# A change to a kernel

A Trainium2 kernel in raw Bass. Each change is traced through the code before it is run; then its result is given, and at the end why.

## The inputs

From the reference program:

~~~python
D_MODEL = 1024
BATCH = 1
SEQ = 128
DEPTH = 2
DEC_BATCH = 1
DEC_SEQ = 128
PAST_LEN = 128
F32 = jnp.float32
GRID_W = 64
HEAD_DIM = 64
HEADS_PER_GROUP = D_MODEL // (4 * HEAD_DIM)
MIX_WIDTH = 4 * HEADS_PER_GROUP * HEAD_DIM
WIN_HEADS = HEADS_PER_GROUP
WIN_KV_HEADS = WIN_HEADS // 2
WINDOW = 128
BLOCK = 128
DIFF_HEADS = HEADS_PER_GROUP
DIFF_HALF = HEAD_DIM // 2
MLA_HEADS = HEADS_PER_GROUP
MLA_Q_RANK = 3 * D_MODEL // 16
MLA_KV_RANK = D_MODEL // 8
MLA_NOPE = HEAD_DIM
MLA_ROPE = HEAD_DIM // 2
MLA_VDIM = HEAD_DIM
NA_HEADS = HEADS_PER_GROUP
NA_ROWS = 8
NA_COLS = 16
D_FF = ((8 * D_MODEL // 3 + 127) // 128) * 128
N_EXPERTS = 8
TOP_K = 2
D_FF_EXPERT = 7 * D_MODEL // 2
ROPE_THETA = 10000.0
EPS = 1e-6
NEG_INF = -1e30
DENSE_KEY_LIMIT = 2048
Q_BLOCK = 128
IN_WIDTH = sum(IN_SIZES)
kernel_name = 'hybrid_diffusion_parallel_heads_step'
~~~

The reference program's inputs, by name, type and shape:

~~~text
x_prompt: float32 [1, 128, 1024]
x_sample: float32 [1, 128, 1024]
cache_win_k: float32 [1, 2, 2, 128, 64]
cache_win_v: float32 [1, 2, 2, 128, 64]
cache_diff_k: float32 [1, 2, 4, 128, 64]
cache_diff_v: float32 [1, 2, 4, 128, 64]
cache_mla_ckv: float32 [1, 2, 128, 128]
cache_mla_kpe: float32 [1, 2, 128, 32]
cache_na_k: float32 [1, 2, 4, 128, 64]
cache_na_v: float32 [1, 2, 4, 128, 64]
c: float32 [1, 1024]
c_ctx: float32 [1024]
w_ada: float32 [2, 1024, 6144]
b_ada: float32 [2, 6144]
norm_mix_pre: float32 [2, 1024]
norm_mix_post: float32 [2, 1024]
norm_ffn_pre: float32 [2, 1024]
norm_ffn_post: float32 [2, 1024]
w_in: float32 [2, 1024, 2400]
w_o: float32 [2, 1024, 1024]
win_sink: float32 [2, 4]
diff_lq1: float32 [2, 32]
diff_lk1: float32 [2, 32]
diff_lq2: float32 [2, 32]
diff_lk2: float32 [2, 32]
diff_subln: float32 [2, 64]
mla_q_norm: float32 [2, 192]
mla_kv_norm: float32 [2, 128]
mla_wuq: float32 [2, 192, 384]
mla_wukv: float32 [2, 128, 512]
na_rpb: float32 [2, 4, 15, 31]
ffn_w_gate: float32 [1, 1024, 2816]
ffn_w_up: float32 [1, 1024, 2816]
ffn_w_down: float32 [1, 2816, 1024]
moe_router: float32 [1, 1024, 8]
moe_w_gate: float32 [1, 8, 1024, 3584]
moe_w_up: float32 [1, 8, 1024, 3584]
moe_w_down: float32 [1, 8, 3584, 1024]
~~~

## The kernel

This version passes the check below. Parts that the changes do not touch are left out, as marked.

~~~python
import math
from contextlib import ExitStack
import numpy as np
import concourse.bass as bass
from concourse import mybir
F32 = mybir.dt.float32
F32R = mybir.dt.float32r
I32 = mybir.dt.int32
ALU = mybir.AluOpType
ACT = mybir.ActivationFunctionType
AX = mybir.AxisListType.X
P = 128
D = 1024
KT = D // P
# ... lines 15 to 19 left out
RPB_R, RPB_C = 15, 31
IN_W = 2400
FF = 2816
NE = 8
FE = 3584
QR = 192
UNIT = 2048
NRAW = 6
NSPL = 3
WIN_N = 480
NWIN = IN_W // WIN_N
NFF = FF // 256
NJ = FE // 512
CAP = P
QA, KA, VA, QB, KB, VB, CQ, CKV, KPE, QD, KD, VD = 0, 256, 384, 512, 768, 1024, 1280, 1472, 1600, 1632, 1888, 2144
C_ID, C_UP, C_ONE, C_IOTA, C_ANTI, C_MASK = 0, 128, 256, 384, 512, 640
C_COS64, C_SIN64, C_COS32, C_SIN32, C_REV8, C_NEGH, C_SEL = 768, 832, 896, 928, 960, 968, 970
# ... lines 37 to 41 left out
K_WK, K_DK, K_NK, K_CKV, K_KPE, K_N = 0, 128, 384, 640, 768, 800
V_W, V_D, V_N, V_ALL = 0, 128, 384, 640
R_SINK, R_LAM, R_SUB, R_QN, R_KVN, R_N = 0, 4, 132, 196, 388, 516
# ... lines 45 to 50 left out
SCALE = {"A": HD ** -0.5, "B0": 32 ** -0.5, "B1": 32 ** -0.5, "D": HD ** -0.5, "C": 96 ** -0.5}
# ... lines 52 to 78 left out
    ffn = [("ffn", 0, n) for n in range(3 * NFF)]
    def ada(l, *ns):
        return [("ada", l, n) for n in ns]
# ... lines 82 to 96 left out
ADA = [u for u in STREAM if u[0] == "ada"]
SPLIT = [u for u in STREAM if u[0] != "ada"]
# ... lines 99 to 117 stand in the diff
            return p
# ... lines 119 to 123 left out
def win_u(l, j):
    return SPLIT.index(("win", l, 0)) + 2 * j
def wo_u(l, j):
    return SPLIT.index(("wo", l, 0)) + 2 * j
def y0_count(l, which, j=0):
    return 3 if which else 3 * l + j + 1
def y1_end(l, which, j=0):
    return FFN_U + 3 * NFF if which else wo_u(l, j) + 2
def sq_count(l, which, s, j=0):
    return 6 * l + 4 * which + (s if which else 2 * j + s) + 1
def bcast_row(src, l, n, parts=P):
    return bass.AP(tensor=src.tensor, offset=l * n, ap=[[0, parts], [1, n]])
def program(nc, ins, outs):
    (x_prompt, x_sample, cwk, cwv, cdk, cdv, cckv, ckpe, cnk, cnv, c_lat, c_ctx, w_ada, b_ada,
     n_mix_pre, n_mix_post, n_ffn_pre, n_ffn_post, w_in, w_o, win_sink, lq1, lk1, lq2, lk2, subln,
     q_norm, kv_norm, wuq_d, wukv_d, rpb, fwg, fwu, fwd, router, mwg, mwu, mwd, consts) = ins
    (y_prompt, y_sample, nwk, nwv, ndk, ndv, nckv, nkpe, nnk, nnv) = outs
    with ExitStack() as ctx:
        def sb(name, shape, dt=F32):
            return ctx.enter_context(nc.sbuf_tensor(name, shape, dt))
        def sem(name):
            return ctx.enter_context(nc.semaphore(name))
# ... lines 146 to 150 left out
        region = sb("region", [P, REGION])
        def region_r(name, o, shape):
# ... lines 153 to 158 stand in the diff
        x_hi_at = nc.sbuf_base
# ... lines 160 to 163 left out
        mrow = sb("mrow", [P, 2, 512])
        mod = sb("mod", [P, DEPTH, 6, KT, 2])
        mtmp = sb("mtmp", [P, KT, 2])
        bcol = sb("bcol", [P, DEPTH, 6, KT])
        gcol = sb("gcol", [P, 4, DEPTH, KT])
        stat = sb("stat", [P, 144])
        par = sb("par", [P, R_N])
        small = sb("small", [P, 256])
        otmp = sb("otmp", [P, 256])
# ... lines 173 to 183 left out
        proj = [region[:, s * IN_W:(s + 1) * IN_W] for s in range(2)]
# ... lines 185 to 191 left out
        kcache = region[:, o3:o3 + K_N]
# ... lines 193 to 197 left out
        hT = [region[:, D * s:D * (s + 1)] for s in range(2)]
        hrow = [region[:, 2048 + D * s:2048 + D * (s + 1)] for s in range(2)]
        sil = region[:, 4096:4608]
        hid = region[:, 4608:5120]
        acc = [region[:, 6144 + D * s:6144 + D * (s + 1)] for s in range(2)]
# ... lines 203 to 207 left out
        rtr = region[:, 9152:9216].rearrange("p (k e) -> p k e", k=KT)
        kp4 = [xn[:, 0, 384:512], xn[:, 1, 0:128], xn[:, 1, 128:256]]
# ... lines 210 to 214 left out
        ps = ctx.enter_context(nc.psum_tensor("ps", [P, 8, 512], F32))
        def ident(n=P):
            return cst[0:n, C_ID:C_ID + n]
        def h_of(l, which):
            return hT if which else hTn
        raw_in = [sem(f"raw_in{i}") for i in range(NRAW)]
        hi_done, lo_done, hi_used, used = sem("hi_done"), sem("lo_done"), sem("unit_hi_used"), sem("unit_used")
        in_cst, in_c, in_g = sem("in_cst"), sem("in_c"), sem("in_g")
        in_x = [sem("in_x0"), sem("in_x1")]
        in_rtr = sem("in_rtr")
        in_layer = [sem("in_layer0"), sem("in_layer1")]
        cond_T, cond_ready = sem("cond_T"), sem("cond_ready")
        col_T = sem("col_T")
# ... lines 228 to 234 stand in the diff
        cnorm = sem("c_norm")
        m_done = sem("moe_done")
        qr_ready = sem("qr_ready")
        prep_mm = [sem("prep_mm0"), sem("prep_mm1")]
# ... lines 239 to 243 left out
        psq, prs, gb, gbs, x_upd = (sem(n) for n in ("post_sq", "post_rstd", "gate_bcast", "gate_bcast_sbuf", "x_updated"))
        f_sil, f_h, f_T, f_hi, f_lo = (sem(n) for n in ("ffn_silu", "ffn_h", "ffn_hT", "ffn_h_hi", "ffn_h_lo"))
        r_mm, r_rowT, r_row, r_diff, r_exp, r_pos, r_ready = (sem(n) for n in ("rt_logits", "rt_rows", "rt_rows_evac", "rt_diff", "rt_exp", "rt_pos", "rt_ready"))
        m_pick, m_gath, m_xhi, m_xlo, m_pw, m_bT, m_back = (sem(n) for n in ("moe_pick", "moe_gather", "moe_x_hi", "moe_x_lo", "moe_pick_w", "moe_back_T", "moe_back"))
        m_sil, m_h, m_T, m_hi, m_lo = (sem(n) for n in ("moe_silu", "moe_h", "moe_hT", "moe_h_hi", "moe_h_lo"))
        m_y0, m_y1, m_c, m_acc = (sem(n) for n in ("moe_y_half0", "moe_y_half1", "moe_comb", "moe_acc"))
        out_ctx = [sem("out_ctx0"), sem("out_ctx1")]
        out_x = sem("out_x")
        pool_step, act_step, dve_step = sem("pool_step"), sem("act_step"), sem("dve_step")
        NOUT = 8 * 16
        N_LAYER = (6 + 2 + 6 + 8 + 4) * 16
        def row_ps(m):
            return ps[:, row_bank(m), :]
        def col_ps(l, k):
            return ps[:, COL_BANK.get((l, k), 1), 0:16]
# ... lines 259 to 296 left out
        def T_bank(l, which, s):
            return 4 * s if l or which else 2 * s
# ... lines 299 to 311 left out
            return ps[:, 4:6, :].rearrange("p a (b k) -> p (a b) k", b=2)
# ... lines 313 to 320 stand in the diff
        def _(sp):
# ... lines 322 to 337 left out
            def ffn_gu(slot, w, f):
                fetch(slot, raw[:, slot, :].rearrange("p (k n) -> p k n", k=KT),
                      w[0, :, bass.ds(256 * f, 256)].rearrange("(k p) n -> p k n", p=P))
            def ffn_d(slot, f):
                fetch(slot, raw[:, slot, :].rearrange("p (t n) -> p t n", t=2),
                      fwd[0, bass.ds(256 * f, 256), :].rearrange("(t p) n -> p t n", p=P))
            def load(r):
                what, l, n = STREAM[r]
                if what == "ada":
                    rows4(r, w_ada[l], 512 * (n % 2), 512, 512 * (n // 2))
                elif what == "win":
                    rows4(r, w_in[l], 512 * (n % 2), WIN_N, WIN_N * (n // 2))
                elif what == "wo":
                    rows4(r, w_o[l], 512 * (n % 2), 512, 512 * (n // 2))
                else:
                    slot_free(r)
                    f, k = (n + 1) // 3, (n + 1) % 3
                    if n < 2:
                        ffn_gu(r % NRAW, (fwg, fwu)[n], 0)
                    elif n == 3 * NFF - 1:
                        ffn_d(r % NRAW, NFF - 1)
                    elif k < 2:
# ... lines 360 to 378 stand in the diff
                      w[0, bass.ds(e, 1), 512 * h:512 * h + 512, bass.ds(512 * j, 512)]
# ... lines 380 to 434 left out
        def _(pool):
            steps = [0]
            def link(i):
                steps[0] += 1
                i.then_inc(pool_step, 1)
                pool.wait_ge(pool_step, steps[0])
# ... lines 441 to 498 left out
            def context_outputs(l):
# ... lines 500 to 505 left out
                pool.dma_start(nckv[0, l], proj[0][:, CKV:CKV + P]).then_inc(out_ctx[l], 16)
            for l in range(DEPTH):
                if l == 0:
                    pool.memset(qz[:, 4:6, :, :, :], 0.0)
# ... lines 510 to 516 stand in the diff
                    pool.wait_ge(csq, n + 1)
# ... lines 518 to 544 left out
        def _(act):
# ... lines 546 to 553 left out
            def split_to(end):
                for u in range(split[0], end):
                    hi(0, u)
                split[0] = max(split[0], end)
            steps = [0]
            def link(i):
                steps[0] += 1
                i.then_inc(act_step, 1)
                act.wait_ge(act_step, steps[0])
            act.wait_ge(in_c, 32)
            act.activation(rows_s, rows_c, ACT.Silu).then_inc(cond_silu, 1)
            def rows(l, k):
                m = SECTIONS.index((l, k))
                if m >= 2:
                    act.wait_ge(col_T, m - 1)
                act.wait_ge(ada_used, ada_end(l, 4 * k + 3))
                act.activation(mrow[:, m % 2, :], row_ps(m), ACT.Copy).then_inc(row_evac, 1)
# ... lines 571 to 577 left out
            def norm_scale(l, which, s):
                q = 4 * l + 2 * which + s
                act.wait_ge(nrs, q + 1)
# ... lines 581 to 590 stand in the diff
# ... lines 591 to 622 left out
            def post_sq(l, which, s):
                q = 4 * l + 2 * which + s
                act.wait_ge(psq, sq_count(l, 1, s) - 1)
                if q < 6:
                    y_done(l, 1, s)
                    src, dst = ps[:, 2 + 2 * s:4 + 2 * s, :], junk.rearrange("p (a b) -> p a b", a=2)
# ... lines 629 to 638 stand in the diff
                    act.activation(sil.rearrange("p (s n) -> p s n", s=2), ps[:, 6:8, 0:256], ACT.Silu).then_inc(f_sil, 1)
                def h_round(f):
                    act.wait_ge(f_T, f + 1)
                    act.activation(h_hi[:, :], ps[:, 0, :], ACT.Copy).then_inc(f_hi, 1)
                def block(t, c, f, begun=False):
                    if not begun:
# ... lines 645 to 662 stand in the diff
                split_to(FFN_U + 3 * NFF)
                split_to(win_u(1, 0) + 1)
                rows(1, 0)
# ... lines 666 to 675 stand in the diff
            def gathered_hi(n):
                act.wait_ge(m_gath, n + 1)
                act.activation(x_hi[:, 0, :].rearrange("p (a b) -> p a b", a=2), ps[:, 4:6, :], ACT.Copy).then_inc(m_xhi, 1)
# ... lines 679 to 730 left out
            for l in range(DEPTH):
                if l == 0:
                    for s in range(2):
                        norm_sq(0, 0, s)
                    for s in range(2):
# ... lines 736 to 775 stand in the diff
# ... lines 776 to 785 left out
                for s in range(2):
                    act.wait_ge(oT, 2 * l + s + 1)
# ... lines 788 to 814 stand in the diff
# ... lines 815 to 821 left out
        def _(dve):
            steps, split = [0], [0]
            def link(i):
                steps[0] += 1
                i.then_inc(dve_step, 1)
                dve.wait_ge(dve_step, steps[0])
# ... lines 828 to 833 left out
            def split_to(end):
                for u in range(split[0], end):
                    lo(0, u)
                split[0] = max(split[0], end)
            def b2(v, n):
                return v.unsqueeze(2).to_broadcast([P, v.shape[1], n])
# ... lines 840 to 850 left out
            def section(l, k):
# ... lines 852 to 862 stand in the diff
                dve.wait_ge(mod_ready, sections[0])
# ... lines 864 to 877 stand in the diff
                    n = slice(512 * h, 512 * h + 512)
                    dve.wait_ge(nhi, 2 * q + h + 1)
                    dve.tensor_sub(x_lo[:, s, n], h_of(l, which)[s][:, n], x_hi[:, s, n]).then_inc(nlo, 1)
# ... lines 881 to 954 left out
            def soft_out(l, i):
# ... lines 956 to 970 left out
                if it == "B1":
# ... lines 972 to 974 left out
                    dve.tensor_reduce(stat[:, st:st + 4], otmp[:, :].rearrange("p (h d) -> p h d", h=4), AX,
                                      ALU.add).then_inc(dsq, 1)
# ... lines 977 to 983 stand in the diff
# ... lines 984 to 991 left out
            def ffn():
# ... lines 993 to 999 left out
                def block(t, c, f, begun=False, middle=None):
                    if not begun:
                        lo(t, c)
                    lo(t, c + 1)
                    h_rest(f)
                    if middle is not None:
# ... lines 1006 to 1020 stand in the diff
                h_rest(NFF - 1)
                section(1, 0)
                split_to(win_u(1, 0) + 2)
            def route():
                R = [rt[:, i, :].rearrange("p (s e) -> p s e", s=2) for i in range(8)]
# ... lines 1026 to 1029 left out
                def first_max(sel, v, m):
                    link(dve.tensor_reduce(m, v, AX, ALU.max))
                    link(dve.tensor_tensor(eq, v, b2(m, NE), ALU.is_equal))
# ... lines 1033 to 1048 stand in the diff
                link(dve.tensor_mul(g2, ex, g1))
# ... lines 1050 to 1052 left out
                link(dve.memset(pos[:, :, :, :], -1.0 - 2 * P))
# ... lines 1054 to 1068 stand in the diff
                    dve.tensor_scalar(pick[:, s, :], iota, pos[:, p, s, bass.ds(e, 1)], None, ALU.is_equal)
# ... lines 1070 to 1133 left out
            for l in range(DEPTH):
                lam_init = 0.8 - 0.6 * math.exp(-0.3 * l)
                if l == 0:
# ... lines 1137 to 1139 left out
                    for s in range(2):
                        dve.wait_ge(nT, 2 * s + 2)
                        last = dve.tensor_tensor(h[s], ps[:, 2 * s:2 * s + 2, :].rearrange("p a (b t) -> p (a b) t", t=P),
                                                 b2(mod[:, 0, 1, :, s], P), ALU.mult)
# ... lines 1144 to 1152 stand in the diff
                    split_to(2)
                else:
# ... lines 1155 to 1160 stand in the diff
                        norm_lo(1, 0, s)
                for j in range(NWIN):
                    split_to(min(win_u(l, j) + 4, win_u(l, NWIN)))
                    dve.wait_ge(used, win_u(l, j) + 2)
# ... lines 1165 to 1190 stand in the diff
                                                    scale=1.0, scalar=0.0, op0=ALU.mult, op1=ALU.add, accum_out=lam[:, i:i + 1])
# ... lines 1192 to 1219 left out
                for s in range(2):
# ... lines 1221 to 1223 left out
                    if s == 0:
                        split_to(wo_u(l, 0) + 3)
# ... lines 1226 to 1232 stand in the diff
                dve.wait_ge(out_ctx[l], NOUT)
# ... lines 1234 to 1239 left out
                if l == 0:
                    norm_lo(l, 1, 1)
# ... lines 1242 to 1247 stand in the diff
            n = dve.value_load(flag[0:1, 0:1], min_val=0, max_val=2 * P)
# ... lines 1249 to 1256 left out
        def _(pe):
# ... lines 1258 to 1302 left out
            def columns(l, k):
                m = SECTIONS.index((l, k))
# ... lines 1305 to 1321 stand in the diff
                    last = pe.transpose(ps[:, T_bank(l, which, s) + k // 4, cols(k % 4, P)], xn[:, s, cols(k, P)], ident())
                    if k % 4 == 3:
                        last.then_inc(nT, 1)
            def norm_ready(l, which, s, h):
# ... lines 1326 to 1339 stand in the diff
            def prep(l, s, k):
# ... lines 1341 to 1493 left out
            def out_projection(l):
                out_T(l, 0)
                for j in range(2):
                    for s in range(2):
# ... lines 1498 to 1504 left out
                                out_T(l, 1)
# ... lines 1506 to 1512 stand in the diff
                    ada(l, n)
            def dense():
                def gate_up(t, c, up):
                    products(t, c, [(ps[:, 6 + s, 256 * up:256 * up + 256], *xcols(s, k), cols(k, 256), k == 0, k == KT - 1)
                                    for s in range(2) for k in range(KT)])
                def hidden_T(f):
                    pe.wait_ge(f_h, f + 1)
                    for s in range(2):
                        for r in range(2):
                            last = pe.transpose(ps[:, 0, cols(2 * s + r, P)], hid[:, 256 * s + P * r:256 * s + P * r + P], ident())
                    last.then_inc(f_T, 1)
                def down(t, c, f, first=False, final=False):
                    pe.wait_ge(f_hi, f + 1)
                    pe.wait_ge(f_lo, f + 1)
                    products(t, c, [(ps[:, 2 + 2 * s + n, :], h_hi[:, 256 * s + P * r:256 * s + P * r + P],
# ... lines 1528 to 1541 stand in the diff
                    for up in range(2):
                        products_of(s, FFN_U + up,
                                    [(ps[:, 6 + s, 256 * up:256 * up + 256], *xcols(s, k), cols(k, 256), k == 0, k == KT - 1)
# ... lines 1545 to 1572 stand in the diff
                pe.wait_ge(f_lo, f + 1)
                for s in range(2):
# ... lines 1575 to 1578 left out
                    if s == 0:
# ... lines 1580 to 1604 stand in the diff
# ... lines 1605 to 1611 left out
                def gate_up(t, c, up):
                    for h in range(2):
                        products(t, c + h, [(ps[:, 6 + up, :], *xcols(0, 4 * h + k), cols(k, 512), h == 0 and k == 0, h == 1 and k == 3)
                                            for k in range(4)])
                def hidden_T(n):
                    pe.wait_ge(m_h, n + 2)
                    for r in range(4):
                        last = pe.transpose(ps[:, 0, cols(r, P)], hid[:, cols(r, P)], ident())
                    last.then_inc(m_T, 1)
                def down(t, c, n, first=False, final=False):
                    pe.wait_ge(m_hi, n + 1)
                    pe.wait_ge(m_lo, n + 1)
                    for h in range(2):
                        products(t, c + h, [(ps[:, 2 + q, :], h_hi[:, cols(2 * h + r, P)], h_lo[:, cols(2 * h + r, P)],
                                             slice(1024 * r + 512 * q, 1024 * r + 512 * q + 512),
                                             first and h == 0 and r == 0, final and h == 1 and r == 1)
                                            for r in range(2) for q in range(2)])
# ... lines 1629 to 1637 left out
                def expert(e, first):
# ... lines 1639 to 1668 left out
                    gather(e + 1)
# ... lines 1670 to 1675 stand in the diff
                expert(0, True)
# ... lines 1677 to 1679 left out
            for l in range(DEPTH):
# ... lines 1681 to 1715 left out
# ... lines 1716 to 1725 stand in the diff
# ... lines 1726 to 1749 left out
~~~

## The check

Each version is built for the chip and then run in the instruction-level simulator with its race detector on. The run must end, and the outputs must be finite and agree with the reference within bounds. A version can fail by a data race, a semaphore race, a deadlock, NaN or inf, wrong values, a read of memory that it has not written, or a refusal by the build. The simulator fills memory that was never written with NaN and refuses most reads of bytes that still belong to an earlier tile.

## Change 1, to the kernel above

~~~diff
--- before.py
+++ after.py
@@ -99,19 +99,21 @@
 AT = {u: r for r, u in enumerate(STREAM)}
 FFN_U = SPLIT.index(("ffn", 0, 0))
 MOE_R, MOE_U = len(STREAM), len(SPLIT)
-FLOOP = 3
-FTAIL = 8 + 6 * (FLOOP - 1)
 SECTIONS = [(l, k) for l in range(DEPTH) for k in (1, 0, 2, 3, 4, 5)]
 ROW_BANK = {(0, 1): 7, (0, 0): 6, (1, 1): 1, (1, 0): 1}
-COL_BANK = {(0, 1): 7, (0, 0): 6}
+COL_BANK = {(0, 1): 7, (0, 0): 6, (1, 5): 3}
 def row_bank(m):
     return ROW_BANK.get(SECTIONS[m], 7)
 def slot(c):
     if c < 9:
         return (c + 2) % 3
-    if c == 9 or c == win_u(1, NWIN) - 1:
+    if c == 9:
         return 0
-    return c % 3 if c < win_u(1, NWIN) else (c + 1) % 3
+    if c == FFN_U + 1:
+        return 3
+    if c <= FFN_U:
+        return c % 3
+    return (c + 2) % 3 if c < win_u(1, NWIN) else -c % 3
 def prev_in_slot(c):
     for p in range(c - 1, c - 7, -1):
         if p >= 0 and slot(p) == slot(c):
@@ -153,6 +155,7 @@
             return nc.alloc_sbuf_tensor_at(name, shape, F32R, offset=region_at + 4 * o)
         y_hi, y_lo = region_r("y_hi", 5120, [P, D]), region_r("y_lo", 9216, [P, D])
         back = region_r("back", 8704, [P, 2, P])
+        w_hi4, w_lo4 = region_r("w_hi4", 2048, [P, UNIT]), region_r("w_lo4", 5120, [P, UNIT])
         cst = sb("cst", [P, C_N])
         x = sb("x", [P, 2, D])
         xn = sb("xn", [P, 2, D])
@@ -228,7 +231,8 @@
         qz_zero, cond_silu, init_T, init_cols = sem("qz_zero"), sem("cond_silu"), sem("init_T"), sem("init_cols")
         ada_used, row_evac, mod_ready = sem("ada_unit_used"), sem("row_evac"), sem("mod_ready")
         win_mm0, y_mm0 = sem("win_s0_done"), sem("y_s0_done")
-        nsq, nrs, nxn, nT, nh, nhi, nlo = (sem(n) for n in ("norm_sq", "norm_rstd", "norm_rows", "norm_T", "norm_h", "norm_hi", "norm_lo"))
+        nsq, nrs, nxn, nT, nhi, nlo = (sem(n) for n in ("norm_sq", "norm_rstd", "norm_rows", "norm_T", "norm_hi", "norm_lo"))
+        nh = [sem("norm_h_half0"), sem("norm_h_half1")]
         win_evac = [sem("win_evac0"), sem("win_evac1")]
         roped, kp4_ready = sem("roped"), [sem("kp4_ready0"), sem("kp4_ready1")]
         csq, crs = sem("c_sq"), sem("c_rstd")
@@ -313,8 +317,12 @@
         def width(u):
             return 4 * WIN_N if u < MOE_U and SPLIT[u][0] == "win" else UNIT
         def split_hi(c, n):
+            if slot(c) == 3:
+                return w_hi4[:, n]
             return w_hi[:, slot(c), n] if slot(c) < 2 else w_hi3[:, n]
         def split_lo(c, n):
+            if slot(c) == 3:
+                return w_lo4[:, n]
             return w_lo[:, slot(c), n] if slot(c) < 2 else w_lo3[:, n]
         block = ctx.enter_context(nc.Block())
         @block.sync
@@ -360,19 +368,7 @@
                         ffn_gu(r % NRAW, (fwg, fwu)[k], f)
                     else:
                         ffn_d(r % NRAW, f - 1)
-            for r in range(AT["ffn", 0, 8]):
-                load(r)
-            with sp.Fori(1, FLOOP) as i:
-                for k in range(2):
-                    for q in range(3):
-                        n = 2 + 3 * k + q
-                        sp.wait_ge(lo_done, 6 * i + (FFN_U + n - NRAW + 1))
-                        slot = AT["ffn", 0, n] % NRAW
-                        if q < 2:
-                            ffn_gu(slot, (fwg, fwu)[q], 2 * i + (k + 1))
-                        else:
-                            ffn_d(slot, 2 * i + k)
-            for r in range(AT["ffn", 0, FTAIL], MOE_R):
+            for r in range(MOE_R):
                 load(r)
             def moe_gu(slot, w, e, j, h):
                 fetch(slot, raw[:, slot, :].rearrange("p (k n) -> p k n", k=4),
@@ -510,7 +506,7 @@
                     for s in range(2):
                         norm_rstd(0, 0, s)
                     layer_loads(0)
-                pool.wait_ge(used, win_u(l, 3) + 1)
+                pool.wait_ge(used, max(c for c in range(win_u(l, 0), win_u(l, NWIN)) if slot(c) == 2) + 1)
                 pool.memset(qz[:, 0:4, :, :, :], 0.0).then_inc(qz_zero, 1)
                 for s in range(2):
                     n = 2 * l + s
@@ -581,10 +577,21 @@
                 for h in range(2):
                     act.activation(xn[:, s, 512 * h:512 * h + 512], x[:, s, 512 * h:512 * h + 512], ACT.Copy,
                                    scale=stat[:, 3 * q + 2:3 * q + 3]).then_inc(nxn, 1)
+            def norm_h(l, which, s):
+                q = 4 * l + 2 * which + s
+                h = h_of(l, which)[s]
+                act.wait_ge(nT, 2 * q + 2)
+                act.wait_ge(mod_ready, SECTIONS.index((l, 3 * which + (0 if which == 0 else 1))) + 1)
+                for k in range(4, KT):
+                    src, scale = ps[:, T_bank(l, which, s) + 1, P * (k - 4):P * (k - 4) + P], mod[:, l, 3 * which + 1, k, s:s + 1]
+                    if q < 2:
+                        src, scale = h[:, P * k:P * k + P], 1.0
+                    last = act.activation(h[:, P * k:P * k + P], src, ACT.Identity, bias=mod[:, l, 3 * which, k, s:s + 1], scale=scale)
+                last.then_inc(nh[1], 1)
             def norm_hi(l, which, s):
                 q = 4 * l + 2 * which + s
                 for h in range(2):
-                    act.wait_ge(nh, 2 * q + h + 1)
+                    act.wait_ge(nh[h], q + 1)
                     act.activation(x_hi[:, s, 512 * h:512 * h + 512], h_of(l, which)[s][:, 512 * h:512 * h + 512],
                                    ACT.Copy).then_inc(nhi, 1)
             def prep(l, k):
@@ -629,10 +636,9 @@
                 else:
                     src, dst = acc[s], junk
                 act.activation(dst, src, ACT.Square, accum_out=stat[:, 24 + 3 * q:25 + 3 * q]).then_inc(psq, 1)
-            def gate_rows(l, which, s, b):
-                q = 4 * l + 2 * which + s
-                act.wait_ge(gb, q + 1)
-                act.activation(xn[:, s, :].rearrange("p (a b) -> p a b", a=2), ps[:, b:b + 2, :], ACT.Copy).then_inc(gbs, 1)
+            def gate_rows(l, which, s, n, b):
+                act.wait_ge(gb, 2 * (4 * l + 2 * which + s) + n + 1)
+                act.activation(xn[:, s, 512 * n:512 * n + 512], ps[:, b, :], ACT.Copy).then_inc(gbs, 1)
             def ffn():
                 def silu(gu_end):
                     act.wait_ge(used, gu_end)
@@ -645,18 +651,13 @@
                         hi(t, c)
                     hi(t, c + 1)
                     h_round(f)
+                    if 1 <= f <= 4:
+                        gate_rows(0, 1, (f - 1) // 2, (f - 1) % 2, 1)
                     hi(t, c + 2)
                     silu(6 * t + c + 2)
-                for s in range(2):
-                    gate_rows(0, 1, s, 2 + 2 * s)
                 silu(FFN_U + 2)
-                for k in range(2):
-                    block(0, FFN_U + 2 + 3 * k, k, begun=k == 0)
-                with act.Fori(1, FLOOP) as i:
-                    for k in range(2):
-                        block(i, FFN_U + 2 + 3 * k, 2 * i + k)
-                for f in range(2 * FLOOP, NFF - 1):
-                    block(0, FFN_U + 2 + 3 * f, f)
+                for f in range(NFF - 1):
+                    block(0, FFN_U + 2 + 3 * f, f, begun=f == 0)
                     if f == 7:
                         rows(1, 1)
                 split[0] = FFN_U + 2 + 3 * (NFF - 1)
@@ -666,10 +667,13 @@
                 h_round(NFF - 1)
                 split_to(win_u(1, 0) + 2)
             def route():
-                act.wait_ge(r_rowT, 1)
-                act.activation(hrow[0].rearrange("p (a b) -> p a b", a=2), ps[:, 0:2, :], ACT.Copy).then_inc(r_row, 1)
                 for s in range(2):
-                    gate_rows(1, 1, s, 2 * s)
+                    act.wait_ge(r_rowT, s + 1)
+                    act.activation(hrow[s].rearrange("p (a b) -> p a b", a=2), ps[:, 4 * s:4 * s + 2, :], ACT.Copy).then_inc(r_row, 1)
+                    if s == 0:
+                        split_to(MOE_U + 3)
+                    for n in range(2):
+                        gate_rows(1, 1, s, n, 6 + n)
                 act.wait_ge(r_diff, 1)
                 act.activation(rt[:, 11, 8:10], rt[:, 11, 6:8], ACT.Exp).then_inc(r_exp, 1)
                 act.activation(rt[:, 9, 0:1], rt[:, 11, 6:7], ACT.Copy).then_inc(m_sil, 1)
@@ -736,40 +740,43 @@
                         norm_scale(0, 0, s)
                     rows(0, 1)
                     rows(0, 0)
-                    norm_hi(0, 0, 0)
-                    split_to(1)
-                    norm_hi(0, 0, 1)
-                    split_to(2)
+                    for s in range(2):
+                        norm_h(0, 0, s)
+                        norm_hi(0, 0, s)
+                        split_to(s + 1)
                 else:
                     for s in range(2):
                         post_sq(0, 1, s)
                     norm_sq(1, 0, 0)
                     norm_scale(1, 0, 0)
                     norm_sq(1, 0, 1)
+                    norm_h(1, 0, 0)
                     norm_hi(1, 0, 0)
                     norm_scale(1, 0, 1)
+                    norm_h(1, 0, 1)
                     norm_hi(1, 0, 1)
                     rows(1, 2)
                     act.wait_ge(out_ctx[0], NOUT)
+                def c_sq(s):
+                    act.wait_ge(win_evac[s], NWIN * l + NWIN - 1)
+                    o, r = 192 * s, 48 + 6 * (2 * l + s)
+                    act.activation(xn[:, 0, o:o + QR], proj[s][:, CQ:CQ + QR], ACT.Square, accum_out=stat[:, r:r + 1])
+                    act.activation(otmp[:, 128 * s:128 * s + P], proj[s][:, CKV:CKV + P], ACT.Square,
+                                   accum_out=stat[:, r + 1:r + 2]).then_inc(csq, 1)
                 for j in range(NWIN):
                     split_to(min(win_u(l, j) + 3, win_u(l, NWIN)))
+                    if j == NWIN - 1:
+                        c_sq(1)
                     act.wait_ge(win_mm0, NWIN * l + j + 1)
                     for dst, src in proj_copies(0, j):
                         last = act.activation(dst, src, ACT.Copy)
                     last.then_inc(win_evac[0], 1)
+                    if j == NWIN - 2:
+                        c_sq(0)
+                        act.activation(kp4[0].rearrange("p (h d) -> p h d", h=4),
+                                       proj[0][:, KPE:KPE + 32].unsqueeze(1).to_broadcast([P, 4, 32]), ACT.Copy).then_inc(kp4_ready[0], 1)
                     split_to(min(win_u(l, j) + 4, win_u(l, NWIN)))
-                def c_sq(s):
-                    act.wait_ge(win_evac[s], NWIN * (l + 1))
-                    o, r = 192 * s, 48 + 6 * (2 * l + s)
-                    act.activation(xn[:, 0, o:o + QR], proj[s][:, CQ:CQ + QR], ACT.Square, accum_out=stat[:, r:r + 1])
-                    act.activation(otmp[:, 128 * s:128 * s + P], proj[s][:, CKV:CKV + P], ACT.Square,
-                                   accum_out=stat[:, r + 1:r + 2]).then_inc(csq, 1)
-                c_sq(0)
-                act.activation(kp4[0].rearrange("p (h d) -> p h d", h=4),
-                               proj[0][:, KPE:KPE + 32].unsqueeze(1).to_broadcast([P, 4, 32]), ACT.Copy).then_inc(kp4_ready[0], 1)
                 for k in range(len(FIRST[0])):
-                    if k == 1:
-                        c_sq(1)
                     prep(l, k)
                 act.wait_ge(lam_s, l + 1)
                 act.activation(lam[:, 2:4], lam[:, 0:2], ACT.Exp).then_inc(lam_e, 1)
@@ -788,27 +795,34 @@
                     act.activation(x_hi[:, s, :].rearrange("p (a b) -> p a b", a=2), o_T(s), ACT.Copy).then_inc(o_hi, 1)
                     if s == 0:
                         split_to(wo_u(l, 0) + 3)
-                gate_rows(l, 0, 0, 0)
+                for n in range(2):
+                    gate_rows(l, 0, 0, n, n)
                 post_half(l, 0, 0)
                 split_to(wo_u(l, 0) + 4)
-                gate_rows(l, 0, 1, 0)
+                for n in range(2):
+                    gate_rows(l, 0, 1, n, n)
                 post_half(l, 1, 0)
-                split_to(wo_u(l, 2) + 1)
+                act.wait_ge(out_ctx[l], NOUT)
+                split_to(wo_u(l, 2) + 2 - l)
                 post_half(l, 0, 1)
                 norm_sq(l, 1, 0)
                 norm_scale(l, 1, 0)
                 post_half(l, 1, 1)
+                norm_h(l, 1, 0)
                 if l == 0:
                     norm_hi(l, 1, 0)
-                split_to(wo_u(l, 2) + 2)
                 norm_sq(l, 1, 1)
+                if l:
+                    rows(l, 5)
                 norm_scale(l, 1, 1)
-                rows(l, 5)
+                if l == 0:
+                    rows(l, 5)
+                norm_h(l, 1, 1)
                 if l == 0:
                     norm_hi(l, 1, 1)
                     split_to(FFN_U + 3)
                     ffn()
-            split_to(MOE_U + 3)
+            split_to(MOE_U + 2)
             route()
             moe(0)
             act.wait_ge(r_ready, 1)
@@ -852,11 +866,15 @@
                 sections[0] += 1
                 assert SECTIONS[sections[0] - 1] == (l, k)
                 dve.wait_ge(col_T, sections[0])
-                src = col_ps(l, k).rearrange("p (k s) -> p k s", s=2)
+                src = col_ps(l, k).rearrange("p (t i s) -> p i t s", i=2, s=2)
+                def col(v):
+                    return v.rearrange("p (i t) -> p i t", i=2).unsqueeze(3).to_broadcast([P, 2, 4, 2])
+                def two(v):
+                    return v.rearrange("p (i t) s -> p i t s", i=2)
                 if k % 3 == 0:
-                    dve.tensor_tensor(mod[:, l, k, :, :], src, b2(bcol[:, l, k, :], 2), ALU.add).then_inc(mod_ready, 1)
+                    dve.tensor_tensor(two(mod[:, l, k, :, :]), src, col(bcol[:, l, k, :]), ALU.add).then_inc(mod_ready, 1)
                 else:
-                    link(dve.tensor_tensor(mtmp[:, :, :], src, b2(bcol[:, l, k, :], 2), ALU.add))
+                    link(dve.tensor_tensor(two(mtmp[:, :, :]), src, col(bcol[:, l, k, :]), ALU.add))
                     g = gcol[:, {1: 0, 2: 1, 4: 2, 5: 3}[k], l, :]
                     dve.scalar_tensor_tensor(out=mod[:, l, k, :, :], in0=mtmp[:, :, :], scalar=1.0 if k % 3 == 1 else 0.0,
                                              in1=b2(g, 2), op0=ALU.add, op1=ALU.mult).then_inc(mod_ready, 1)
@@ -864,14 +882,12 @@
             def norm_h(l, which, s):
                 q = 4 * l + 2 * which + s
                 h = h_of(l, which)[s]
-                for k in range(KT):
-                    if k % 4 == 0:
-                        dve.wait_ge(nT, 2 * q + k // 4 + 1)
-                    last = dve.tensor_scalar(h[:, P * k:P * k + P], ps[:, T_bank(l, which, s) + k // 4, P * (k % 4):P * (k % 4) + P],
+                dve.wait_ge(nT, 2 * q + 1)
+                for k in range(4):
+                    last = dve.tensor_scalar(h[:, P * k:P * k + P], ps[:, T_bank(l, which, s), P * k:P * k + P],
                                              mod[:, l, 3 * which + 1, k, s:s + 1], mod[:, l, 3 * which, k, s:s + 1],
                                              ALU.mult, ALU.add)
-                    if k % 4 == 3:
-                        last.then_inc(nh, 1)
+                last.then_inc(nh[0], 1)
             def norm_lo(l, which, s):
                 q = 4 * l + 2 * which + s
                 for h in range(2):
@@ -977,7 +993,7 @@
             def gated(l, which, s, j=None):
                 q = 4 * l + 2 * which + s
                 dve.wait_ge(psq, sq_count(l, which, s, j))
-                dve.wait_ge(gbs, q + 1)
+                dve.wait_ge(gbs, 2 * q + 2)
                 g = xn[:, s, :].rearrange("p (a b) -> p a b", a=2)
                 y = ps[:, 2 + 2 * s:4 + 2 * s, :] if q < 6 else acc[s].rearrange("p (a b) -> p a b", a=2)
                 if j is None:
@@ -1006,15 +1022,9 @@
                         section(*middle)
                     lo(t, c + 2)
                     hidden(f + 1)
-                section(0, 5)
                 hidden(0)
-                for k in range(2):
-                    block(0, FFN_U + 2 + 3 * k, k, begun=k == 0)
-                with dve.Fori(1, FLOOP) as i:
-                    for k in range(2):
-                        block(i, FFN_U + 2 + 3 * k, 2 * i + k)
-                for f in range(2 * FLOOP, NFF - 1):
-                    block(0, FFN_U + 2 + 3 * f, f, middle=(1, 1) if f == 8 else None)
+                for f in range(NFF - 1):
+                    block(0, FFN_U + 2 + 3 * f, f, begun=f == 0, middle={0: (0, 5), 8: (1, 1)}.get(f))
                 split[0] = FFN_U + 2 + 3 * (NFF - 1)
                 split_to(FFN_U + 3 * NFF)
                 split_to(win_u(1, 0) + 1)
@@ -1033,16 +1043,16 @@
                     link(dve.tensor_tensor(eq, eq, rev, ALU.mult))
                     link(dve.tensor_reduce(t, eq, AX, ALU.max))
                     link(dve.tensor_tensor(sel, eq, b2(t, NE), ALU.is_equal))
-                dve.wait_ge(r_rowT, 2)
-                dve.tensor_copy(hrow[1].rearrange("p (a b) -> p a b", a=2), ps[:, 2:4, :]).then_inc(r_row, 1)
                 dve.wait_ge(r_mm, 1)
-                link(dve.tensor_copy(logit, ps[:, 4, 0:16].rearrange("p (s e) -> p s e", s=2)))
+                link(dve.tensor_copy(logit, ps[:, 2, 0:16].rearrange("p (s e) -> p s e", s=2)))
                 first_max(sel1, logit, m1)
                 link(dve.scalar_tensor_tensor(out=rest, in0=sel1, scalar=-3.0e38, in1=logit, op0=ALU.mult, op1=ALU.add))
                 first_max(sel2, rest, m2)
                 link(dve.tensor_add(mask, sel1, sel2))
                 dve.tensor_sub(dm, m2, m1).then_inc(r_diff, 1)
-                split_to(MOE_U + 3)
+                for s in range(2):
+                    last = dve.memset(acc[s], 0.0)
+                last.then_inc(m_h, 1)
                 dve.wait_ge(r_exp, 1)
                 link(dve.tensor_scalar(tmp[:, 0, 0:2], ex, 1.0, None, ALU.add))
                 link(dve.reciprocal(g1, tmp[:, 0, 0:2]))
@@ -1054,15 +1064,12 @@
                 link(dve.tensor_add(comb[:, :, 0:NE], wt, tmp))
                 dve.wait_ge(r_pos, 1)
                 for s in range(2):
-                    link(dve.scalar_tensor_tensor(out=tmp[:, s, :], in0=ps[:, 6, 8 * s:8 * s + 8], scalar=1.0,
+                    link(dve.scalar_tensor_tensor(out=tmp[:, s, :], in0=ps[:, 3, 8 * s:8 * s + 8], scalar=1.0,
                                                   in1=mask[:, s, :], op0=ALU.add, op1=ALU.mult))
                 for p in range(2):
                     link(dve.tensor_scalar(pos[:, p, :, 0:NE], tmp, 1.0 + CAP * p, None, ALU.subtract))
-                link(dve.tensor_reduce(mx[:, 0:1], ps[:, 6, 16:24], AX, ALU.max))
+                link(dve.tensor_reduce(mx[:, 0:1], ps[:, 3, 16:24], AX, ALU.max))
                 dve.tensor_copy(flag[:, :], mx[:, 0:1]).then_inc(r_ready, 1)
-                for s in range(2):
-                    last = dve.memset(acc[s], 0.0)
-                last.then_inc(m_h, 1)
             def picks(p, e):
                 iota = cst[:, C_IOTA:C_IOTA + P]
                 for s in range(2):
@@ -1144,9 +1151,7 @@
                     link(last)
                     section(0, 0)
                     for s in range(2):
-                        for n in range(2):
-                            dve.tensor_tensor(h[s][:, 4 * n:4 * n + 4, :], h[s][:, 4 * n:4 * n + 4, :],
-                                              b2(mod[:, 0, 0, 4 * n:4 * n + 4, s], P), ALU.add).then_inc(nh, 1)
+                        dve.tensor_tensor(h[s][:, 0:4, :], h[s][:, 0:4, :], b2(mod[:, 0, 0, 0:4, s], P), ALU.add).then_inc(nh[0], 1)
                     norm_lo(0, 0, 0)
                     split_to(1)
                     norm_lo(0, 0, 1)
@@ -1155,6 +1160,7 @@
                     gated(0, 1, 0)
                     residual(0, 1, 0)
                     gated(0, 1, 1)
+                    dve.wait_ge(nrs, 5)
                     residual(0, 1, 1)
                     for s in range(2):
                         norm_h(1, 0, s)
@@ -1165,26 +1171,29 @@
                     for dst, src in proj_copies(1, j):
                         last = dve.tensor_copy(dst, src)
                     last.then_inc(win_evac[1], 1)
-                dve.wait_ge(win_evac[1], NWIN * (l + 1))
-                dve.wait_ge(in_layer[l], N_LAYER)
-                if l == 0:
-                    dve.wait_ge(in_cst, 16)
-                link(rope(proj[1][:, QA:QA + 384], 6, 64))
-                link(rope(proj[1][:, QB:QB + 512], 16, 32))
-                link(rope(proj[1][:, KPE:KPE + 32], 1, 32))
-                dve.tensor_copy(kp4[1].rearrange("p (h d) -> p h d", h=4),
-                                proj[1][:, KPE:KPE + 32].unsqueeze(1).to_broadcast([P, 4, 32])).then_inc(roped, 1)
-                dve.tensor_copy(kp4[2].rearrange("p (h d) -> p h d", h=4),
-                                kcache[:, K_KPE:K_KPE + 32].unsqueeze(1).to_broadcast([P, 4, 32])).then_inc(kp4_ready[1], 1)
-                for s in range(2):
-                    dve.wait_ge(crs, 2 * l + s + 1)
-                    r = 48 + 6 * (2 * l + s)
-                    for o, n, g, c in ((CQ, QR, R_QN, 4), (CKV, P, R_KVN, 5)):
-                        v = proj[s][:, o:o + n]
-                        last = dve.scalar_tensor_tensor(out=v, in0=v, scalar=stat[:, r + c:r + c + 1], in1=par[:, g:g + n],
-                                                        op0=ALU.mult, op1=ALU.mult)
-                    last.then_inc(cnorm, 1)
-                dve.wait_ge(cnorm, 2 * l + 2)
+                    if j == 1:
+                        dve.wait_ge(win_evac[1], NWIN * l + 2)
+                        link(rope(proj[1][:, QA:QA + 384], 6, 64))
+                    if j == 2:
+                        dve.wait_ge(win_evac[1], NWIN * l + 3)
+                        link(rope(proj[1][:, QB:QB + 512], 16, 32))
+                        dve.wait_ge(in_layer[l], N_LAYER)
+                        dve.tensor_copy(kp4[2].rearrange("p (h d) -> p h d", h=4),
+                                        kcache[:, K_KPE:K_KPE + 32].unsqueeze(1).to_broadcast([P, 4, 32])).then_inc(kp4_ready[1], 1)
+                    if j == 3:
+                        dve.wait_ge(win_evac[1], NWIN * l + 4)
+                        link(rope(proj[1][:, KPE:KPE + 32], 1, 32))
+                        dve.tensor_copy(kp4[1].rearrange("p (h d) -> p h d", h=4),
+                                        proj[1][:, KPE:KPE + 32].unsqueeze(1).to_broadcast([P, 4, 32])).then_inc(roped, 1)
+                        for s in range(2):
+                            dve.wait_ge(crs, 2 * l + s + 1)
+                            r = 48 + 6 * (2 * l + s)
+                            for o, n, g, c in ((CQ, QR, R_QN, 4), (CKV, P, R_KVN, 5)):
+                                v = proj[s][:, o:o + n]
+                                last = dve.scalar_tensor_tensor(out=v, in0=v, scalar=stat[:, r + c:r + c + 1], in1=par[:, g:g + n],
+                                                                op0=ALU.mult, op1=ALU.mult)
+                            last.then_inc(cnorm, 1)
+                        dve.wait_ge(cnorm, 2 * l + 2)
                 for i in range(2):
                     o = R_LAM + 64 * i
                     last = dve.tensor_tensor_reduce(out=xn[:, 1, 512 + 32 * i:544 + 32 * i], in0=par[:, o:o + 32], in1=par[:, o + 32:o + 64],
@@ -1226,7 +1235,7 @@
                 gated(l, 0, 0, 0)
                 split_to(wo_u(l, 0) + 4)
                 gated(l, 0, 1, 0)
-                split_to(wo_u(l, 2) + 1)
+                split_to(wo_u(l, 2) + 2 - l)
                 gated(l, 0, 0, 1)
                 residual(l, 0, 0)
                 gated(l, 0, 1, 1)
@@ -1242,6 +1251,7 @@
                     split_to(FFN_U + 3)
                     ffn()
             section(1, 5)
+            split_to(MOE_U + 3)
             route()
             moe(0)
             dve.wait_ge(r_ready, 1)
@@ -1305,17 +1315,16 @@
                 pe.wait_ge(row_evac, m + 1)
                 if m:
                     pe.wait_ge(mod_ready, m)
-                for kt in range(KT):
-                    sel = C_SEL + 2 * (kt // 4)
-                    last = pe.matmul(col_ps(l, k)[:, 2 * kt:2 * kt + 2], mrow[:, m % 2, P * (kt % 4):P * (kt % 4) + P],
-                                     cst[:, sel:sel + 2], start=True, stop=True)
+                for kt in range(4):
+                    last = pe.matmul(col_ps(l, k)[:, 4 * kt:4 * kt + 4], mrow[:, m % 2, P * kt:P * kt + P],
+                                     cst[:, C_SEL:C_SEL + 4], start=True, stop=True)
                 last.then_inc(col_T, 1)
             def cols(k, n):
                 return slice(n * k, n * k + n)
             def norm_T(l, which, s):
                 q = 4 * l + 2 * which + s
                 if q >= 2:
-                    pe.wait_ge(gbs, q - q % 2)
+                    pe.wait_ge(gbs, 2 * (q - q % 2))
                 for k in range(KT):
                     if k % 4 == 0:
                         pe.wait_ge(nxn, 2 * q + k // 4 + 1)
@@ -1326,14 +1335,11 @@
                 q = 4 * l + 2 * which + s
                 pe.wait_ge(nhi, 2 * q + h + 1)
                 pe.wait_ge(nlo, 2 * q + h + 1)
-            def gates(l, which, s, b):
-                q = 4 * l + 2 * which + s
+            def gates(l, which, s, n, b):
                 k = 3 * which + 2
                 pe.wait_ge(mod_ready, SECTIONS.index((l, k)) + 1)
-                if s:
-                    pe.wait_ge(gbs, q)
-                for i in range(KT):
-                    last = pe.matmul(ps[:, b + i // 4, cols(i % 4, P)], mod[:, l, k, i, s:s + 1].to_broadcast([P, P]), ident(),
+                for i in range(4):
+                    last = pe.matmul(ps[:, b, cols(i, P)], mod[:, l, k, 4 * n + i, s:s + 1].to_broadcast([P, P]), ident(),
                                      start=True, stop=True)
                 last.then_inc(gb, 1)
             prep_last = {}
@@ -1506,7 +1512,10 @@
                         if s == 0:
                             last.then_inc(y_mm0, 1)
                         if j == 0:
-                            gates(l, 0, s, 0)
+                            if s:
+                                pe.wait_ge(gbs, 2 * (4 * l + 1))
+                            for n in range(2):
+                                gates(l, 0, s, n, n)
                 ada(l, 20)
                 norm_T(l, 1, 0)
                 for n in (21, 22, 23):
@@ -1528,14 +1537,24 @@
                                      h_lo[:, 256 * s + P * r:256 * s + P * r + P], slice(1024 * r + 512 * n, 1024 * r + 512 * n + 512),
                                      first and r == 0, final and r == 1)
                                     for s in range(2) for r in range(2) for n in range(2)])
-                def block(t, c, f, first=False, middle=None):
+                def block(c, f):
                     pe.wait_ge(f_h, f + 1)
-                    gate_up(t, c, 0)
+                    gate_up(0, c, 0)
                     hidden_T(f)
-                    if middle is not None:
-                        columns(*middle)
-                    gate_up(t, c + 1, 1)
-                    down(t, c + 2, f, first=first)
+                    if f == 0:
+                        columns(0, 5)
+                    if 1 <= f <= 4:
+                        pe.wait_ge(gbs, f + 3)
+                        gates(0, 1, (f - 1) // 2, (f - 1) % 2, 1)
+                    if f == 8:
+                        columns(1, 1)
+                    gate_up(0, c + 1, 1)
+                    if f == 9:
+                        ada(1, 2)
+                        ada(1, 3)
+                    down(0, c + 2, f, first=f == 0)
+                    for n in {6: (4, 5), 7: (6, 7), 8: (0, 1)}.get(f, ()):
+                        ada(1, n)
                 for s in range(2):
                     if s:
                         pe.wait_ge(row_evac, SECTIONS.index((0, 5)) + 1)
@@ -1545,28 +1564,9 @@
                                      for k in range(KT)], None if up else lambda h: norm_ready(0, 1, s, h))
                         if s == up == 0:
                             norm_T(0, 1, 1)
-                columns(0, 5)
-                for s in range(2):
-                    gates(0, 1, s, 2 + 2 * s)
-                pe.wait_ge(gbs, 4)
-                for k in range(2):
-                    block(0, FFN_U + 2 + 3 * k, k, first=k == 0)
-                with pe.Fori(1, FLOOP) as i:
-                    for k in range(2):
-                        block(i, FFN_U + 2 + 3 * k, 2 * i + k)
-                for f in range(2 * FLOOP, NFF - 2):
-                    block(0, FFN_U + 2 + 3 * f, f, middle=(1, 1) if f == 8 else None)
-                    for n in {6: (4, 5), 7: (6, 7), 8: (0, 1)}[f]:
-                        ada(1, n)
-                f, c = NFF - 2, FFN_U + 2 + 3 * (NFF - 2)
-                pe.wait_ge(f_h, f + 1)
-                gate_up(0, c, 0)
-                hidden_T(f)
-                gate_up(0, c + 1, 1)
-                for n in (2, 3):
-                    ada(1, n)
-                down(0, c + 2, f)
-                f, c = NFF - 1, c + 3
+                for f in range(NFF - 1):
+                    block(FFN_U + 2 + 3 * f, f)
+                f, c = NFF - 1, FFN_U + 3 * NFF - 1
                 hidden_T(f)
                 columns(1, 0)
                 pe.wait_ge(f_hi, f + 1)
@@ -1580,25 +1580,31 @@
                         last.then_inc(y_mm0, 1)
             def route():
                 pe.wait_ge(in_rtr, 16)
-                pe.wait_ge(nh, 16)
                 for s in range(2):
+                    if s:
+                        columns(1, 5)
+                        norm_T(1, 1, 1)
+                        for n in range(2):
+                            gates(1, 1, 0, n, 6 + n)
+                    for h in range(2):
+                        pe.wait_ge(nh[h], 6 + s + 1)
                     for k in range(KT):
-                        last = pe.matmul(ps[:, 4, cols(s, NE)], hT[s][:, cols(k, P)], rtr[:, k, :], start=k == 0, stop=k == KT - 1)
-                last.then_inc(r_mm, 1)
-                for s in range(2):
+                        last = pe.matmul(ps[:, 2, cols(s, NE)], hT[s][:, cols(k, P)], rtr[:, k, :], start=k == 0, stop=k == KT - 1)
+                    if s:
+                        last.then_inc(r_mm, 1)
                     for k in range(KT):
-                        last = pe.transpose(ps[:, 2 * s + k // 4, cols(k % 4, P)], hT[s][:, cols(k, P)], ident())
+                        last = pe.transpose(ps[:, 4 * s + k // 4, cols(k % 4, P)], hT[s][:, cols(k, P)], ident())
                     last.then_inc(r_rowT, 1)
-                pe.wait_ge(r_row, 2)
-                for s in range(2):
-                    gates(1, 1, s, 2 * s)
+                pe.wait_ge(gbs, 14)
+                for n in range(2):
+                    gates(1, 1, 1, n, 6 + n)
                 pe.wait_ge(r_diff, 1)
                 up, one = cst[:, C_UP:C_UP + P], cst[:, C_ONE:C_ONE + P]
                 mask = [rt[:, 5, cols(s, NE)] for s in range(2)]
                 for n, pair in enumerate(((up, None), (one, up), (one, one))):
                     for s, m in enumerate(pair):
                         if m is not None:
-                            last = pe.matmul(ps[:, 6, cols(n, NE)], m, mask[s], start=s == 0, stop=s == 1 or pair[1] is None)
+                            last = pe.matmul(ps[:, 3, cols(n, NE)], m, mask[s], start=s == 0, stop=s == 1 or pair[1] is None)
                 last.then_inc(r_pos, 1)
             def moe(p):
                 b = MOE_U + 42 * NE * p
@@ -1670,6 +1676,7 @@
                     down(7 * e, b + 40, n0 + (NJ - 1), final=True)
                 if p == 0:
                     pe.wait_ge(r_row, 2)
+                    pe.wait_ge(gbs, 16)
                 else:
                     pe.wait_ge(m_acc, 16)
                 gather(0)
@@ -1716,10 +1723,6 @@
                 if l == 0:
                     dense()
                     pe.wait_ge(f_h, NFF)
-            norm_T(1, 1, 1)
-            pe.wait_ge(nh, 14)
-            columns(1, 5)
-            pe.wait_ge(mod_ready, len(SECTIONS))
             route()
             moe(0)
             pe.wait_ge(r_ready, 1)
~~~

### Trace

1. The hunks in order.
 - `slot`, `COL_BANK`: unit 15 gets slot 3, later units rotate differently, section (1,5) columns go to bank 3.
 - `w_hi4` at region 2048..4096, `w_lo4` at 5120..7168.
 - `nh` becomes two semaphores.
 - `split_hi`/`split_lo` learn slot 3.
 - SP, ACT, DVE and PE FFN loops are unrolled.
 - Pool: the wait before the `qz` memset is recomputed.
 - ACT gains `norm_h` for k 4..7; `gate_rows` goes by half.
 - ACT `route`, `c_sq`, the `out_ctx` wait and the `rows(l, 5)` placement move.
 - DVE: `section` layout, `norm_h` half, `gated` count, FFN section (0,5), route banks 2 and 3, ropes inside the window loop, a `nrs` wait.
 - PE: `columns` with four columns, `gates` by half, out-projection gates, FFN block, `route`, `gbs` 16 before the gather.

2. Slots. Units: win0 0..9, wo0 10..13, FFN 14..46, win1 47..56, wo1 57..60, MoE from 61. New slots: 12→0, 13→1, 14→2, 15→3, 16→0, 17→1, 18→2, 46→0, 47→1, 54→2, 55→0, 56→1, 57→0, 58→2, 59→1, 60→0, 61→2. Predecessors: 16→12, 17→13, 18→14, 57→55, 58→54, 59→56, all within the six looked back. Later ones have period 3, and an expert's 42 units keep the phase. The memset wait: layer 0 slot-2 units are 0, 3, 6, so `used` 7; layer 1 gives 54, so 55. The next slot-2 splits (11, 58) come at `wo_u(l, 0) + 2`, inside the attention loop at i=8, when the last scores that read `qz[:, 0:4]` are done. Holds.

3. Does slot 3 overwrite live bytes? Unit 15 is split at `split_to(wo_u(l, 2) + 2 - l)`, 16 for l=0. ACT first runs `act.wait_ge(out_ctx[l], NOUT)`, covering DMA reads of `proj` (0..4800). It also follows `post_half(l, 1, 0)`, so both j=0 projections and `out_T(0, 1)` are done. By the split's hi/lo pattern DVE's low half follows `hi_done`. FFN uses `hT` 0..2048, `sil`, `hid` 4096..5120: disjoint. `hrow`, `y_hi`, `acc` come later. The homes of `junk` and `kcache`, and the time of layer 1's loads, are left out; no printed line puts them into conflict.

4. Could splitting units 14 and 15 before `post_half(l, 0, 1)` starve on raw slots? Four wo units, four ada (20..23) and the FFN units may stand between. With six raw slots, unit 15 would in the tightest likely order reuse unit 13's slot, whose low split comes before. The exact stream order is left out; that order does not block.

5. `columns`: matmul t writes columns 4t..4t+3 from mrow block t and selectors C_SEL..+3, so column 4t+2i+s equals old kt=4i+t. `"p (t i s) -> p i t s"` against `"(i t)"` for bias, `mtmp` and `mod` matches. Correct.

6. `norm_h` halves. DVE reads bank T_bank, ACT bank T_bank+1, so no shared bank. ACT waits `nT` 2q+2 and `mod_ready` for (l,0) or (l,4), the later of each pair in SECTIONS. For q<2 ACT adds the bias to `h`, multiplied by DVE beforehand; `link(last)` precedes `section(0, 0)`, whose `mod_ready` 2 ACT awaits. `norm_hi` waits `nh[h]` q+1. DVE's low half waits `nhi`, so it sees ACT's half. Orders close.

7. Layer-1 entry. ACT `norm_h(1, 0, 0)` waits `nT` 10 before `norm_scale(1, 0, 1)`; PE needs only row 0's `nxn` and `gbs` 8, which FFN gates supply. DVE's `nrs` 5 needs ACT `norm_sq(1, 0, 0)`, which needs residual of s=0, already issued. No cycle on these lines.

8. FFN bank 1. `columns(0, 5)` at f=0; DVE reads it after `h_rest(0)`; gates at f=1 wait `mod_ready` 6 and `gbs` 4; f=2,3,4 wait 5, 6, 7, each released by ACT's previous `gate_rows`. The gates precede `gate_up(…, 1)`, and ACT waits only `gb`, so neither blocks the other. ada(1,4) writes bank 1 after `down` of f=6, whose `f_hi` 7 follows ACT's fourth gate copy in ACT's FIFO. At f=8, ada(1,0) follows `down`, whose unit's low split follows section (1,1) on DVE. At f=9 ada precedes `down`, as the old tail had it. Last unit: FFN_U+3*11−1=46, the old value.

9. Gate counts: `gb`/`gbs` rise four per (l, which). `gated` waits 2q+2; `norm_T` 2(q−q%2): 4, 8, 12. Out projection s=1 waits 8l+2 before rewriting banks 0 and 1. Consistent.

10. Window loop. `rope` of QA (0..384) needs j=0; QB (512..1024) needs j=2; KPE and CKV end at 1632, inside j=3's 1440..1920. Waits of 2, 3, 4 per layer cover them. Does DVE at j=3 hang on `crs` 2? That needs ACT `c_sq(1)`, at j=4 before `win_mm0`; ACT's earlier unit-9 split needs `hi_used` 8, which PE reaches with units already split by both. Pool's 7 or 55 is reached by j=3. Released. `par` follows `in_layer` at j=2.

11. The removed `in_cst` wait: DVE's `rope` reads cos and sin. DVE has already waited `nT` and `col_T`, from PE instructions that read `ident()` and C_SEL in the same tile, so PE must itself be ordered after that load. PE's wait is left out, but the unchanged transposes need it.

12. `roped` now fires before the j=4 copy of proj[1]. A consumer of KD or VD relying on `roped` alone would race. The waits in PE `prep` are left out; it must also respect evacuation of the window banks. Unsettled, with nothing printed showing a fault.

13. Route. s=0: `nh` 7; logits bank 2 (y consumed before the norm), rows to banks 0,1. s=1: `columns(1, 5)` bank 3, `norm_T` banks 4,5, gates 6,7 after `mod_ready` 12, logits columns 8..15 in bank 2. `start=True` there clears bits only, as the Trainium skill's PSUM page says, and s=0's finished data stays. `r_mm` comes after s=1. Rows to 4,5 wait `nh` 8. `gbs` 14 guards the second gates; positions in bank 3 follow `mod_ready` 12. ACT waits `r_rowT` 1, `gb` 13 and 14, `r_rowT` 2, `gb` 15 and 16: PE's order. `rows(1, 5)` needs ada 21..23, which follow `norm_T(1, 1, 0)`, already fed. The gather waits `r_row` 2 and `gbs` 16, freeing 4..7.

14. The `acc` memset with `m_h` moves after `r_diff`; DVE is still the shown writer, the value stays 1, and region 6144..8192 is idle then.

15. Forecast: no printed line produces a failure. The riskiest new access is `w_lo4`/`w_hi4` over attention's region, closed by the `out_ctx` wait and `hi_done`; `roped`'s earlier signal remains as the smaller unseen risk. A pass is expected.

Verdict before the run: it passes the check (chance of passing: 70 in 100).

### Result

The version passed the check. It also gave the right result on a Trainium2 chip.

## Why change 1 passed

A near version failed with a data race:

~~~text
RaceCondition: Single-core race (core 0)
WRITE(w_hi4_52) without proper synchronization with prior op READ(region) that updates out_ctx0 to 80, but this WRITE only waited on out_ctx0 >= 0. The prior op is SDMA packets on SWDGE queue 0 (qPoolDynamic) engines 0,1,2,3,4,5,6,7,8,9,10,11,12,13,14,15 (#40 on engine 0).
Prior Instruction I-746 :  PL DMACopy out=[dt.float32@out_8_set:[[64, 128], [8192, 4], [1, 64]]] in=[dt.float32@region_set+1888:[[11904, 128], [64, 4], [1, 64]]] queue=qPoolDynamic mode=Copy oob_is_err=True cce_op=AluOpType.bypass single_packet=False ant_dge_precooked=False  update:S[out_ctx0]+=16
[cut]
~~~

From that version to this one:

~~~diff
--- before.py
+++ after.py
@@ -803,4 +803,5 @@
                     gate_rows(l, 0, 1, n, n)
                 post_half(l, 1, 0)
+                act.wait_ge(out_ctx[l], NOUT)
                 split_to(wo_u(l, 2) + 2 - l)
                 post_half(l, 0, 1)
~~~

The risk is slot 3. `if c == FFN_U + 1:` sends unit 15 to `w_hi4`, floats 2048 to 4095 of `region`, which hold the tail of `proj[0]` (0 to 2399) and part of `proj[1]`. The Pool queue's context DMAs still read that tail.

`act.wait_ge(out_ctx[l], NOUT)`, with NOUT = 8 * 16 = 128, stands before `split_to(wo_u(l, 2) + 2 - l)`. For layer 0 that call runs to 16, so it splits unit 15 after all eight DMAs have completed.

The near version lacks only this wait. Its message names a write to `w_hi4_52` that "only waited on out_ctx0 >= 0", against I-746, which raises out_ctx0 to 80. I-746 reads `region_set+1888` in four runs of 64, columns 1888 to 2143: the KD columns of `proj[0]`, going to `nnk`. Columns 2048 to 2143 lie in `w_hi4`. The writer is likely ACT's high-half activation; the message is cut before it.

DVE's own `out_ctx` wait stands after its split and does not order ACT. Before the change, unit 15 went to slot 0, in `w_hi`; no printed line puts that in `region`. The rule comes from the message and the code: an engine's write over bytes that a DMA reads must be ordered after that DMA's completion, here by a wait for its completion semaphore. The near version on a chip: not run.

The trace in hindsight. The forecast was right. Step 3 decided it: it placed `w_hi4` over the attention area and closed it with the `out_ctx` wait on ACT, the one line missing from the near version. Step 1 is loose in one point: it says that ACT's `out_ctx` wait moves, but the diff adds it, and the later `act.wait_ge(out_ctx[0], NOUT)` stays. The recount agrees: unit 15 in slot 3, split end 16, `used` 7 and 55, `gbs` 4 to 7 in the FFN, 14 in `route` and 16 before the gather in `moe`.

Steps 3, 4, 11 and 12 rested partly on left-out lines: the homes of `junk` and `kcache`, the order of `STREAM`, PE's wait for the constants, and `prep`'s waits. Step 4's reuse of unit 13's raw slot was a guess. The pass settles these for the simulator's run, `roped`'s earlier signal included; the chip run gave the right result but does not prove every order.

To carry over. When a weight buffer is laid over a region under a second name, list the DMAs still reading that region and check that the first write is ordered after their full completion count, as here by a wait on the engine making it. A wait on another engine that stands after its own share of the work does not order that write.
